# A change to a kernel

A Trainium2 kernel in raw Bass. Each change is traced through the code before it is run; then its result is given, and at the end why.

## The inputs

From the reference program:

~~~python
D_MODEL = 1024
BATCH = 1
SEQ = 256
DEPTH = 2
PLE_DIM = 256
ROPE_THETA = 500000.0
NORM_EPS = 1e-6
Q_BLOCK = 128
DA_HEADS = 4
DA_DQK = 64
DA_DV = 2 * DA_DQK
DA_ROT = DA_DQK // 4
SSD_HEADS = 8
SSD_HEADDIM = 64
SSD_DINNER = SSD_HEADS * SSD_HEADDIM
SSD_GROUPS = 2
SSD_DSTATE = 128
SSD_CONV = 4
SSD_CHUNK = 128
SSD_CONV_DIM = SSD_DINNER + 2 * SSD_GROUPS * SSD_DSTATE
GLA_HEADS = 4
GLA_DK = 64
GLA_DV = 128
GLA_GATE_RANK = 16
GLA_GATE_NORMALIZER = 16.0
GLA_CHUNK = 64
DA_WIDTH = DA_HEADS * DA_DV
GLA_WIDTH = GLA_HEADS * GLA_DV
MIX_WIDTH = DA_WIDTH + SSD_DINNER + GLA_WIDTH
D_FF = -(-8 * D_MODEL // (3 * 256)) * 256
IN_SIZES = (
    DA_HEADS * 2 * DA_DQK,
    DA_HEADS * 2 * DA_DQK,
    DA_WIDTH,
    SSD_DINNER,
    SSD_CONV_DIM,
    SSD_HEADS,
    GLA_HEADS * GLA_DK,
    GLA_HEADS * GLA_DK,
    GLA_WIDTH,
    GLA_WIDTH,
    GLA_GATE_RANK,
)
IN_COLS = sum(IN_SIZES)
IN_SPLITS = tuple(int(v) for v in np.cumsum(IN_SIZES)[:-1])
DEPTH_2 = 4
def setup_inputs(seed=0):
    out = dict(first_inputs(seed))
    for name, value in second_inputs(seed + 1).items():
        if name != "x":
            out[name + "_2"] = value
    return out
def setup_inputs(seed=0):
    import zlib
    import numpy as np
    out = dict(_drawn_inputs(seed))
    spreads = {}
    factors = {'da_q_norm': 5.793,
     'da_k_norm': 5.641,
     'da_lambda_q1': 4.074,
     'da_lambda_k2': 3.647,
     'da_sub_norm': 5.756,
     'ssd_conv_b': 2.928,
     'ssd_norm': 4.26,
     'gla_b_gate': 8.0,
     'gla_norm': 7.303,
     'ffn_norm': 3.312,
     'norm_gain_2': 7.431,
     'moba_qk_gain_2': 8.0,
     'swa_qk_gain_2': 8.0,
     'swa_sinks_2': 200.0}
    for name, (base, spread) in spreads.items():
        noise = np.random.default_rng([zlib.crc32(name.encode()), seed]).standard_normal(out[name].shape)
        drawn = base * np.exp(spread * noise) if base else spread * noise
        out[name] = __import__('jax').numpy.asarray(drawn.astype(out[name].dtype))
    for name, factor in factors.items():
        out[name] = (out[name] * factor).astype(out[name].dtype)
    return out
~~~

## The kernel

This version passes the check below. Parts that the changes do not touch are left out, as marked.

~~~python
import math
from contextlib import ExitStack
import numpy as np
import concourse.bass as bass
from concourse import mybir
F32 = mybir.dt.float32
F32R = mybir.dt.float32r
BF16 = mybir.dt.bfloat16
I32 = mybir.dt.int32
ALU = mybir.AluOpType
ACT = mybir.ActivationFunctionType
AX = mybir.AxisListType.X
P = 128
D = 1024
KT = D // P
S = 256
TT = S // P
FF = 2816
NF = FF // P
DEPTH = 2
DEPTH_2 = 4
EPS = 1e-6
BIG = 1.0e30
OFF_DA_Q, OFF_DA_K, OFF_DA_V = 0, 512, 1024
OFF_Z, OFF_X, OFF_B, OFF_C, OFF_DT = 1536, 2048, 2560, 2816, 3072
OFF_GQ, OFF_GK, OFF_GV, OFF_GG, OFF_LR = 3080, 3336, 3592, 4104, 4616
HEAD_SCALE = 64 ** -0.5
ADA_TILES = 6 * KT
TWO_PI_PARTS = (6.28125, 0.0019340515136718750, 1.2556659146e-06)
def constants():
# ... lines 31 to 37 left out
    def turn(half, width):
        m = np.zeros((P, P))
        for b in range(0, P, 64):
            for d in range(half):
                m[b + d + half, b + d] = -1.0
                m[b + d, b + d + half] = 1.0
        return m
# ... lines 45 to 50 left out
    keep = np.tile((np.arange(S) % 64 != 0) * 1.0, (P, 1))
# ... lines 52 to 56 left out
    inv = np.where(p % 64 < 16, inv1[p % 8], 0.0)[:, None]
    parts = dict(ident=ident, ones=ones, halves=halves, later=later, upto=upto, turn_da=turn(8, 16),
                 turn=turn(32, 64), causal=causal_neg, window=window_neg, past=past01, keep=keep,
                 tri64=tri64, cos2=cos2, sin2=sin2, inv=inv)
    at, cols = {}, 0
    for name, a in parts.items():
        at[name] = (cols, cols + a.shape[1])
        cols += a.shape[1]
    return np.concatenate([a.astype(np.float32) for a in parts.values()], 1), at
ATT_STEP = dict(v_copied=1, pv_done=1, y_ready=1, scores=2, qk_ready=1, y_high=1)
NORMED = dict(qk_sq=1, qk_ss=1, qk_rs=1, qk_n=1, qk_rot=1, negmax=2, exps=2)
KINDS = {
    "da": dict(ATT_STEP, **NORMED, p_ready=1, p_tr=1, pt_ready=1, y_sq=1, y_ss=1, y_rs=1, y_whole=1),
    "moba": dict(ATT_STEP, **NORMED, p_ready=2, p_tr=2, pt_ready=2),
    "swa": dict(ATT_STEP, **NORMED, p_ready=2, p_tr=2, pt_ready=2),
    "sb": dict(ATT_STEP, s_read=2, sb_log=2, sb_spm=2, sb_later=2, sb_la=2, sb_exp=2, pt_ready=2),
}
SSD = dict.fromkeys("""ssd_z ssd_conv ssd_u ssd_ln ssd_da ssd_act ssd_cum ssd_cumc ssd_xtok ssd_cb ssd_xe ssd_st
                       ssd_m ssd_stc ssd_y ssd_yg ssd_sq ssd_ss ssd_rs ssd_yn""".split(), 1) | dict(ssd_dif=2, ssd_dec=2)
GLA = dict.fromkeys("""gla_lr gla_pgk gla_u gla_ls gla_scan gla_ked gla_e gla_ev gla_dec gla_kee gla_tr gla_kt gla_att
                       gla_attm gla_states gla_st gla_o gla_sq gla_ss gla_rs gla_yn""".split(), 1)
ADA_SLOTS = 4
ADA_BLOCK = ADA_SLOTS * P
ADA_BLOCKS = 6 * D // ADA_BLOCK
SLOT_MIX, SLOT_PLE, SLOT_ADA, SLOT_FF, SLOT_SMALL = 0, 2, 4, 8, 11
N_SLOTS = 15
PART_DOWN = 4
PART_LAST = 2
def split_index(what, f):
    if what == "down":
        return 3 * f + (4 if f < NF - 1 else 2) if isinstance(f, int) else 3 * f + 4
    if isinstance(f, int) and f == 0:
        return 0 if what == "gate" else 1
    return 3 * f - (1 if what == "gate" else 0)
def segments(att, n):
    if att != "swa":
        return [(0, 1, None, True, True, True), (1, n - 1, None, True, True, True), (n - 1, n, None, True, False, False)]
    half = n // 2
    return [(0, 1, 0, True, False, True), (1, half - 1, 0, False, False, True), (half - 1, half, 0, False, True, True),
            (half, half + 1, 1, True, False, True), (half + 1, n - 1, 1, False, False, True),
            (n - 1, n, 1, False, False, False)]
def schedule():
    phases, at = [], {}
    def phase(kind, counts, **more):
        phases.append((kind, dict(at), more))
        for k, v in counts.items():
            at[k] = at.get(k, 0) + v
    def slots(base, uses):
        return {f"slot{base + n}": u for n, u in enumerate(uses)}
    def split(uses):
        return {f"{k}{n}": u for n, u in enumerate(uses) for k in ("slot", "high", "unit_done")}
    def norm(split="", **more):
        counts = dict(squares=4, sumsq=1, rstd=1)
        if split != "ffn" or more["stack"] == 1:
            counts.update(h_ready=KT)
        if more["gain"][0] == "two":
            counts.update(h_scaled=KT)
        if split:
            counts.update(h_high=KT, h_parts=KT)
        if split == "ffn":
            counts.update(w_high=2, **slots(SLOT_FF, [1, 1]))
        phase("norm", counts, split=split, **more)
    def attention(kind, n, **more):
        counts = {k: v * n for k, v in KINDS[kind].items()}
        counts.update(split([n] * 4))
        if kind == "swa":
            counts.update(extra1=2, extra2=2, slot1=2, high1=2, unit_done1=2, slot2=2, v_copied=2)
        counts.update(high2=0, unit_done2=0)
        phase("att", counts, att=kind, n=n, **more)
    def add(**more):
        phase("add", dict(x_ready=4, tiles_done=3), **more)
    def ffn(ada=None, **more):
        counts = dict(silu_ready=NF, mid=NF, mid_high=NF, mid_ready=NF, up_done=NF, down_done=NF,
                      w_high=3 * NF - 2, **slots(SLOT_FF, [NF - 1, NF - 1, NF]))
        if ada is not None:
            counts.update(ada_sums=ADA_BLOCKS, ada_stored=ADA_BLOCKS, **slots(SLOT_ADA, [ADA_BLOCKS] * ADA_SLOTS))
        start = dict(at)
        phase("ffn", counts, ada=ada, **more)
        return start
    phase("setup", dict(x_ready=4))
    for l in range(DEPTH):
        norm(gain=("attn", l), split="att", att="da", layer=l)
        if l == 0:
            phase("setup_2", {})
        attention("da", 4, layer=l)
        for g in range(2):
            phase("ssd", dict(SSD, **slots(SLOT_MIX, [1] * 8), **slots(SLOT_SMALL, [1])), layer=l, g=g)
        for g in range(2):
            phase("gla", dict(GLA, **slots(SLOT_MIX, [1] * 8), **slots(SLOT_SMALL + 1, [1])), layer=l, g=g)
        add(gate=None, last=("slot7", 1))
        norm(gain=("ffn", l), split="ffn", layer=l, stack=1)
        ada_at = ffn(ada=l, layer=l, stack=1)
        add(gate=None, last=("down_done", 0))
        phase("ada_units", {}, ada=l, start=ada_at)
        phase("ple", dict(ple_t=1, ple_tc=1, ple_s=KT, ple_d=KT, x_ready=4,
                          **slots(SLOT_SMALL + 2, [4] * 2), **slots(SLOT_PLE, [4] * 2)), layer=l, start=ada_at)
        phase("ada_end", {}, ada=l, start=ada_at)
    ada_at = None
    for l in range(DEPTH_2):
# ... lines 156 to 162 left out
        add(gate=(l, 2), last=("unit_done3", 0))
# ... lines 164 to 166 left out
        if ada is None:
            ada_at = None
        add(gate=(l, 5), last=("down_done", 0))
    phase("store", dict())
    return phases
def two_stacks(nc, a, table_dram, cols, out):
    phases = schedule()
    ctx = ExitStack()
    with ctx:
        ctx.enter_context(nc.allow_non_contiguous_dma(reason="small parameters"))
        def sb(name, shape, dt=F32):
            return ctx.enter_context(nc.sbuf_tensor(name, shape, dt))
# ... lines 179 to 223 left out
        sink_now = sb("sink_now", [P, 2])
        y_sb = sb("y_sb", [P, 512])
        y_hi = sb("y_hi", [P, 512], F32R)
        y_lo = sb("y_lo", [P, 512], F32R)
        ysq = sb("ysq", [P, 512])
        ada_part, ada_rows = qkc, ysq
        conv, xbc = (x_rows[:, n, :].rearrange("p (j s) -> p j s", j=4) for n in range(2))
        z_sb = sb("z_sb", [P, 2, S])
        dts = sb("dts", [P, 8, 8])
        cum = sb("cum", [P, 8])
        xe = sb("xe", [P, 4, 64])
        b_tok = sb("b_tok", [P, P])
        cbm = sb("cbm", [P, TT, P])
        dif, mt = (sqT[:, 4 * n:4 * n + 4, :].rearrange("p (t a) s -> p t (a s)", t=TT) for n in range(2))
        wend = sb("wend", [P, 4])
        wexp = sb("wexp", [P, 4])
        prev = sb("prev", [P, 256])
        silu_g = sb("silu_g", [P, 2, S])
        mid = sb("mid", [P, 2, S])
        mid_hi = sb("mid_hi", [P, 2, S], F32R)
        mid_lo = sb("mid_lo", [P, 2, S], F32R)
        h_hi = sb("h_hi", [P, KT, S], F32R)
        h_lo = sb("h_lo", [P, KT, S], F32R)
        w_hi = sb("w_hi", [P, PART_DOWN + 1, D], F32R)
        w_lo = sb("w_lo", [P, PART_DOWN + 1, D], F32R)
        attm = sb("attm", [P, 2, S])
        st_sb = pt[:, 0, :]
        zero = sb("zero", [1, 512], BF16)
        epst = sb("epst", [P, 1])
        acc = ctx.enter_context(nc.psum_tensor("acc", [P, KT, S], F32))
        bank = ctx.enter_context(nc.psum_tensor("bank", [P, 4, 512], F32))
        names = sorted({k for _, at, _ in phases for k in at if not k.startswith(("slot", "extra", "high", "unit_done"))})
        sem = {k: ctx.enter_context(nc.semaphore(k)) for k in names}
        slot_full = [ctx.enter_context(nc.semaphore(f"slot_full{n}")) for n in range(N_SLOTS)]
        slot_used = [ctx.enter_context(nc.semaphore(f"slot_used{n}")) for n in range(N_SLOTS)]
        slot_high = [ctx.enter_context(nc.semaphore(f"slot_high{n}")) for n in range(SLOT_FF)]
        unit_done = [ctx.enter_context(nc.semaphore(f"unit_done{n}")) for n in range(SLOT_FF)]
        loaded = ctx.enter_context(nc.semaphore("loaded"))
        x_loaded = ctx.enter_context(nc.semaphore("x_loaded"))
        p_loaded = ctx.enter_context(nc.semaphore("p_loaded"))
        consts_ready = ctx.enter_context(nc.semaphore("consts_ready"))
        params_turned = ctx.enter_context(nc.semaphore("params_turned"))
        params_ready = ctx.enter_context(nc.semaphore("params_ready"))
        x_turned = ctx.enter_context(nc.semaphore("x_turned"))
        rows_ready = ctx.enter_context(nc.semaphore("rows_ready"))
        small_ready = ctx.enter_context(nc.semaphore("small_ready"))
        small_exp = ctx.enter_context(nc.semaphore("small_exp"))
        cact_ready = ctx.enter_context(nc.semaphore("cact_ready"))
        rope_ready = ctx.enter_context(nc.semaphore("rope_ready"))
        reduced = ctx.enter_context(nc.semaphore("reduced"))
        stored = ctx.enter_context(nc.semaphore("stored"))
        def C(name, lo=0, hi=None):
            b, e = cols[name]
            return const[:, b + lo:(e if hi is None else b + hi)]
        def B(n, lo=0, hi=512):
            return bank[:, n, lo:hi]
        def per_head(ap, n):
            return ap.unsqueeze(2).broadcast_to([ap.shape[0], ap.shape[1], n])
        def per_tile(ap, n):
            return ap.unsqueeze(1).broadcast_to([ap.shape[0], n, ap.shape[1]])
        def gain_of(gain):
            if gain[0] == "attn":
                return pcol[:, 0, 8 * gain[1]:8 * gain[1] + 8]
            if gain[0] == "ffn":
                return pcol[:, 0, 16 + 8 * gain[1]:24 + 8 * gain[1]]
            return mod_gain[:, gain[1], gain[2], :]
        CONV_B, C_ROW, SSD_G = 96, 112, 120
        CONV_W, B_GATE, GLA_G, DA_SUB, DA_Q, DA_K, MOBA_G, SWA_G = 0, 64, 68, 70, 72, 74, 76, 78
        N_B = 80
        def qk_gains(kind, l):
            q, k = {"da": (DA_Q + l, DA_K + l), "moba": (MOBA_G, MOBA_G + 1), "swa": (SWA_G, SWA_G + 1)}[kind]
            return pcol[:, 1, q:q + 1], pcol[:, 1, k:k + 1]
        def rows(n, lo, hi):
            return prow[lo:hi, n, :]
        def over(ap, shape):
            return ap.unsqueeze(0).broadcast_to(shape)
        def twice(ap, rows_n):
            return ap.unsqueeze(1).broadcast_to([rows_n, 2, 64])
# ... lines 302 to 332 left out
        def _(sp):
            def unit(w, row_tiles, col, width=P):
                return w[0:row_tiles * P, bass.ds(col, width)].rearrange("(k p) c -> p k c", p=P)
            def mix_slot(n):
                return wslot[:, n, :].rearrange("p (k c) -> p k c", k=KT)
            def load(n, dst, src, uses):
                sp.wait_ge(slot_used[n], uses)
                sp.dma_start(dst, src).then_inc(slot_full[n], 16)
            def ada_unit(ada, n, col, need):
                src = a["ada_w_2"][ada][2 * P * n:2 * P * n + 2 * P, bass.ds(col, ADA_BLOCK)]
                load(SLOT_ADA + n, wslot[:, SLOT_ADA + n, :].rearrange("p (j c) -> p j c", j=2),
                     src.rearrange("(j p) c -> p j c", p=P), need)
            def att_weights(kind, l):
                if kind == "da":
                    return a["w_in"][l], a["w_out"][l], (OFF_DA_Q, OFF_DA_K, OFF_DA_V)
                return a[kind + "_w_in_2"][l // 3], a[kind + "_w_out_2"][l // 3], (0, D, D + P if kind == "swa" else 2 * D)
            def kv_load(w, n, kv, need):
                src = unit(w, KT, D + P * (n - 1) + 64 * kv, 64)
                sp.wait_ge(slot_used[n], need)
                for half in range(2):
                    sp.dma_start(mix_slot(n)[:, :, 64 * half:64 * half + 64], src).then_inc(slot_full[n], 16)
            def ffn_weights(ph):
                names = ("w_ffn_gate", "w_ffn_up", "w_ffn_down") if ph["stack"] == 1 else \
                    ("ffn_w_gate_2", "ffn_w_up_2", "ffn_w_down_2")
                return [a[n][ph["layer"]] for n in names]
            for kind, at, ph in phases:
# ... lines 359 to 413 left out
                elif kind == "ffn":
                    wg, wu, wd = ffn_weights(ph)
                    ada = ph["ada"]
                    g_s, u_s, d_s = SLOT_FF, SLOT_FF + 1, SLOT_FF + 2
                    def two_steps(cols, rows, need, acol, aneed):
                        for b in range(2):
                            if cols[b] is not None:
                                load(g_s, mix_slot(g_s), unit(wg, KT, cols[b]), need[b])
                                load(u_s, mix_slot(u_s), unit(wu, KT, cols[b]), need[2 + b])
                            load(d_s, wslot[:, d_s, :], wd[bass.ds(rows[b], P), :], need[4 + b])
                            if ada is not None:
                                for n in range(2 * b, 2 * b + 2):
                                    ada_unit(ada, n, acol, aneed[n])
                    base = [u[g_s], u[g_s], u[u_s], u[u_s], u[d_s], u[d_s]]
                    with sp.Fori(0, NF // 2 - 1) as i:
                        cols = [sp.snap((2 * i + b) * P + P) for b in range(2)]
                        rows = [sp.snap((2 * i + b) * P) for b in range(2)]
                        need = [sp.snap(2 * i + (base[n] + n % 2 + 1)) for n in range(6)]
                        acol = aneed = None
                        if ada is not None:
                            acol = sp.snap(i * ADA_BLOCK)
                            aneed = [sp.snap(i + u[SLOT_ADA + n] + 1) for n in range(ADA_SLOTS)]
                        two_steps(cols, rows, need, acol, aneed)
                    i = NF // 2 - 1
                    two_steps([(NF - 1) * P, None], [(NF - 2) * P, (NF - 1) * P],
                              [2 * i + base[n] + n % 2 + 1 for n in range(6)],
                              i * ADA_BLOCK, [i + u[SLOT_ADA + n] + 1 for n in range(ADA_SLOTS)])
# ... lines 441 to 458 left out
        def _(pe):
            for n in range(N_SLOTS):
                pe.sem_inc(slot_used[n], 1)
            def wk(n, k):
                return wslot[:, n, P * k:P * k + P]
            def feature_tile(n, dst, uses, at=None):
                pe.wait_ge(slot_full[n], uses)
                for k in range(KT):
                    if at is not None:
                        pe.wait_ge(sem["h_ready"], at + k + 1)
                    mm = pe.matmul(dst, wk(n, k), hT[:, k, :], start=(k == 0), stop=(k == KT - 1))
                mm.then_inc(slot_used[n], 1)
                return mm
            def token_tiles(n, dst, uses):
                pe.wait_ge(slot_full[n], uses)
                for t in range(TT):
                    for k in range(KT):
                        mm = pe.matmul(dst(t), hT[:, k, P * t:P * t + P], wk(n, k), start=(k == 0), stop=(k == KT - 1))
                mm.then_inc(slot_used[n], 1)
            def three(dst, w, cols, hi, lo, start, stop):
                pe.matmul(dst, w_hi[:, w, cols], hi, start=start, stop=False, skip_group_check=True)
                pe.matmul(dst, w_hi[:, w, cols], lo, start=False, stop=False, skip_group_check=True)
                return pe.matmul(dst, w_lo[:, w, cols], hi, start=False, stop=stop, skip_group_check=True)
            def ada_sum(at, block):
                s = SLOT_ADA + ADA_SLOTS - 1
                pe.wait_ge(slot_used[s], at.get(f"slot{s}", 0) + block + 2)
                pe.wait_ge(consts_ready, 1)
                for m in range(ADA_SLOTS):
                    mm = pe.matmul(B(3, m, m + 1), ada_rows[:, P * m:P * m + P], C("ones", 0, 1), start=True, stop=True)
                mm.then_inc(sem["ada_sums"], 1)
            def k_cols(k):
                return slice(P * k, P * k + P)
            def split_tile(n, part, dst, ready, first=None):
                pe.wait_ge(slot_used[n], ready)
                for k in range(KT):
                    if first is not None:
                        pe.wait_ge(sem["h_parts"], first + k + 1)
                    mm = three(dst, part, k_cols(k), h_hi[:, k, :], h_lo[:, k, :], k == 0, k == KT - 1)
                mm.then_inc(unit_done[n], 1)
            def split_out(part, last=False):
                for m in range(KT):
                    mm = three(acc[:, m, :], part, k_cols(m), y_hi[:, 0:S], y_lo[:, 0:S], False, False)
                    tile_added(mm, m, last)
                return mm
            def clear_acc():
                for m in range(4):
                    pe.matmul(acc[:, 2 * m:2 * m + 2, :].rearrange("p m s -> p (m s)"), zero[0:1, 0:P], zero[0:1, :],
                              start=True, stop=False, skip_group_check=True)
            def tile_added(mm, m, last):
                if last and m in (1, 3, 5):
                    mm.then_inc(sem["tiles_done"], 1)
            def add_out(n, y, last=False):
                for m in range(KT):
                    mm = pe.matmul(acc[:, m, :], wk(n, m), y, start=False, stop=False, skip_group_check=True)
                    tile_added(mm, m, last)
                mm.then_inc(slot_used[n], 1)
# ... lines 515 to 522 left out
            for n, rows in enumerate((P, N_B, 96, 96)):
                mm = pe.transpose(B(2, P * n, P * n + rows), prow[0:rows, n, :], const[0:rows, cols["ident"][0]:cols["ident"][0] + rows])
            mm.then_inc(params_turned, 1)
            def attention(ph, at):
# ... lines 527 to 529 left out
                normed = att != "sb"
                def proj_qk(i, ki, fresh, first):
                    h = g("h_parts") - KT if first else None
                    split_tile(0, 0, B(0, 0, 256), g("slot0") + i + 2, h)
                    if fresh:
                        split_tile(1, 1, B(0, 256, 512), g("slot1") + ki + 2)
                def scores(i):
                    pe.wait_ge(sem["qk_ready"], g("qk_ready") + i + 1)
                    pe.wait_ge(consts_ready, 1)
                    for hh in range(2):
                        r = slice(64 * hh, 64 * hh + 64)
                        if att == "sb":
                            pe.matmul(bank[:, 2 + hh, 0:256], qk[r, 256:384], qk[r, 0:256], start=True, stop=True)
                            mm = pe.matmul(bank[:, 2 + hh, 256:384], qk[r, 384:512], qk[r, 128:256], start=True, stop=True)
                        else:
                            pe.matmul(bank[:, 2 + hh, 0:128], qk[r, 0:128], qk[r, 256:384], start=True, stop=True)
                            mm = pe.matmul(bank[:, 2 + hh, 128:384], qk[r, 128:256], qk[r, 256:512], start=True, stop=True)
                        mm.then_inc(sem["scores"], 1)
# ... lines 548 to 563 left out
                def values(i, vi):
                    heads = 1 if att == "da" else 2
                    width = P // heads
                    pe.wait_ge(sem["v_copied"], g("v_copied") + vi + 1)
                    pe.wait_ge(sem["pt_ready"], g("pt_ready") + heads * i + heads)
                    pe.wait_ge(consts_ready, 1)
                    for hh in range(heads):
                        c = slice(width * hh, width * hh + width)
                        pe.matmul(bank[c, y_bank, 0:256], v_sb[:, 0, c], pt[:, hh, 0:256], start=True, stop=False)
                        mm = pe.matmul(bank[c, y_bank, 128:256], v_sb[:, 1, c], pt[:, hh, 256:384], start=False, stop=True)
                    mm.then_inc(sem["pv_done"], 1)
                def proj_v(i, t):
                    if t == 0:
                        loads = 32 if att == "swa" else 16
                        pe.wait_ge(slot_full[2], 16 * (g("slot2") + g("extra2")) + loads * (i + 1))
                        if isinstance(i, int):
                            pe.wait_ge(sem["h_ready"], g("h_ready"))
                    for k in range(KT):
                        mm = pe.matmul(B(1, 256 + P * t, 384 + P * t), hT[:, k, P * t:P * t + P], wk(2, k),
                                       start=(k == 0), stop=(k == KT - 1))
                    if t == 1:
                        mm.then_inc(slot_used[2], 1)
                def norm_sums(i, width):
                    pe.wait_ge(sem["qk_sq"], g("qk_sq") + i + 1)
                    pe.matmul(B(2, 0, width), C("halves"), sq2[:, 0:width], start=True, stop=True).then_inc(sem["qk_ss"], 1)
                def out_sums(i):
                    pe.wait_ge(sem["y_sq"], g("y_sq") + i + 1)
                    pe.matmul(B(2, 0, 256), C("ones"), ysq[:, 0:256], start=True, stop=True).then_inc(sem["y_ss"], 1)
                def out(i, last=False):
                    pe.wait_ge(slot_used[3], g("slot3") + i + 2)
                    pe.wait_ge(sem["y_ready"], g("y_ready") + i + 1)
                    split_out(PART_DOWN, last).then_inc(unit_done[3], 1)
# ... lines 596 to 644 left out
            for kind, at, ph in phases:
# ... lines 646 to 656 left out
                elif kind == "ssd":
# ... lines 658 to 696 left out
                    for h in range(4):
                        j, r = h // 2, slice(64 * (h % 2), 64 * (h % 2) + 64)
                        for t in range(TT):
                            mm = pe.matmul(bank[r, 2, 256 * j + P * t:256 * j + P * t + P], xdt[:, t, h, :],
# ... lines 701 to 715 left out
                elif kind == "gla":
# ... lines 717 to 738 left out
                    for c in range(4):
                        t, r = c // 2, slice(64 * (c % 2), 64 * (c % 2) + 64)
                        for hh in range(2):
                            d = slice(64 * hh, 64 * hh + 64)
                            mm = pe.matmul(bank[r, hh, P * t + r.start:P * t + r.stop], qk[d, 256 + 64 * c:320 + 64 * c],
                                           qk[d, 64 * c:64 * c + 64], start=True, stop=True)
                    mm.then_inc(sem["gla_att"], 1)
                    pe.wait_ge(sem["gla_kt"], g("gla_kt") + 1)
                    for c in range(3):
                        t, r = c // 2, slice(64 * (c % 2), 64 * (c % 2) + 64)
                        for hh in range(2):
                            d = slice(64 * hh, 64 * hh + 64)
                            dst = bank[d, 3, 0:P] if c == 1 else bank[d, 2, 256 + 64 * c:384 + 64 * c]
                            mm = pe.matmul(dst, qkn[r, P * t + d.start:P * t + d.stop], v_sb[r, t, P * hh:P * hh + P],
# ... lines 753 to 757 left out
                    for hh in range(2):
                        d = slice(64 * hh, 64 * hh + 64)
                        for t in range(TT):
                            pe.matmul(bank[:, hh, 256 + P * t:384 + P * t], v_sb[:, t, P * hh:P * hh + P], attm[:, hh, P * t:P * t + P],
                                      start=True, stop=False)
                            for c in ((1,) if t == 0 else (2, 3)):
                                mm = pe.matmul(bank[:, hh, 256 + 64 * c:320 + 64 * c], st[d, P * (c - 1):P * c],
                                               qk[d, 64 * c:64 * c + 64], start=False, stop=(c != 2))
                    mm.then_inc(sem["gla_o"], 1)
                    pe.wait_ge(sem["gla_sq"], g("gla_sq") + 1)
                    pe.matmul(B(2), C("ones"), ysq[:, :], start=True, stop=True).then_inc(sem["gla_ss"], 1)
                    pe.wait_ge(sem["gla_yn"], g("gla_yn") + 1)
                    for j in range(2):
                        pe.wait_ge(slot_full[6 + j], full(6 + j))
                        add_out(6 + j, y_sb[:, 256 * j:256 * j + 256], last=(gg == 1 and j == 1))
                elif kind == "ffn":
                    ada = ph["ada"]
                    def up(f, b, first=False):
                        for n in range(2):
                            s = SLOT_FF + n
                            pe.wait_ge(slot_used[s], g(f"slot{s}") + f + 1)
                            for k in range(KT):
                                if first and n == 0:
                                    pe.wait_ge(sem["h_parts"], g("h_parts") - KT + k + 1)
                                mm = three(B(b, 256 * n, 256 * n + 256), 2 * b + n, slice(P * k, P * k + P),
                                           h_hi[:, k, :], h_lo[:, k, :], k == 0, k == KT - 1)
                        mm.then_inc(sem["up_done"], 1)
                    def down(f, b, part=PART_DOWN, last=False):
                        s = SLOT_FF + 2
                        pe.wait_ge(slot_used[s], g(f"slot{s}") + f + 2)
                        pe.wait_ge(sem["mid_ready"], g("mid_ready") + f + 1)
                        for m in range(KT):
                            mm = three(acc[:, m, :], part, slice(P * m, P * m + P), mid_hi[:, b, :], mid_lo[:, b, :],
                                       False, False)
                            tile_added(mm, m, last)
                        mm.then_inc(sem["down_done"], 1)
                    def two_chunks(i, block):
                        up(2 * i + 1, 1)
                        if block is not None and ada is not None:
                            ada_sum(at, block)
                        down(2 * i, 0)
                        up(2 * i + 2, 0)
                        down(2 * i + 1, 1)
                    up(0, 0, first=True)
                    two_chunks(0, None)
                    with pe.Fori(1, NF // 2 - 1) as i:
                        two_chunks(i, i - 1)
                    up(NF - 1, 1)
                    if ada is not None:
                        ada_sum(at, NF // 2 - 2)
                    down(NF - 2, 0)
                    down(NF - 1, 1, PART_LAST, last=True)
                    if ada is not None:
                        ada_sum(at, NF // 2 - 1)
                elif kind == "ada_end":
                    if at.get("ple_d"):
# ... lines 814 to 852 left out
        def _(act):
            act.dma_start(x_rows[:, :, :], a["x"][0].rearrange("(t p) d -> p t d", p=P)).then_inc(x_loaded, 16)
            act.dma_start(const[:, :], table_dram).then_inc(x_loaded, 16)
            for dst, src in loads:
                act.dma_start(dst, src).then_inc(loaded, 16)
            def copy(dst, src):
                return act.activation(dst, src, ACT.Copy)
            def inverse_root(dst, src, n):
                act.activation(dst, src, ACT.Ln, scale=1.0 / n, bias=epst[:, 0:1])
                act.drain()
                return act.activation(dst, dst, ACT.Exp, scale=-0.5)
            def log_one_plus_exp(tmp, src, scale=1.0):
                act.activation(tmp, src, ACT.Abs, scale=scale)
                act.drain()
                act.activation(tmp, tmp, ACT.Exp, scale=-1.0)
                act.drain()
                return act.activation(tmp, tmp, ACT.Ln, bias=1.0)
            def load_p(l):
                act.dma_start(p_rows[:, :, :], a["p"][l, 0].rearrange("(t p) d -> p t d", p=P)).then_inc(p_loaded, 16)
            LN_EXP = "natural_log_exp_and_others"
            act.wait_ge(x_turned, 1)
            load_p(0)
            def mix_high(n, part, loads):
                act.wait_ge(slot_full[n], loads)
                copy(w_hi[:, part, :], wslot[:, n, :]).then_inc(slot_high[n], 1)
            def unit_loads(at, att, n, i):
                return 16 * (at.get(f"slot{n}", 0) + at.get(f"extra{n}", 0)) + (32 if att == "swa" and n == 1 else 16) * (i + 1)
            def attention(ph, at):
# ... lines 881 to 884 left out
                def whole(i, prior, kv, fresh, new_kv, more):
                    ki = i if kv is None else kv
                    width = 512 if fresh else 256
                    if i is not None:
                        last = 1 if fresh else 0
                        act.wait_ge(unit_done[last], g(f"unit_done{last}") + (ki if fresh else i) + 1)
                        if att == "sb":
                            copy(qk[:, :], B(0)).then_inc(sem["qk_ready"], 1)
                        else:
                            act.activation(sq2[:, 0:width], B(0, 0, width), ACT.Square).then_inc(sem["qk_sq"], 1)
                    if prior is not None:
                        for hh in range(heads):
# ... lines 897 to 899 left out
                            else:
                                act.wait_ge(sem["p_tr"], g("p_tr") + heads * prior + hh + 1)
                                copy(pt[:, hh, :], bank[:, 2 + hh, 0:384]).then_inc(sem["pt_ready"], 1)
                    if i is not None and att != "sb":
                        act.wait_ge(sem["qk_ss"], g("qk_ss") + i + 1)
                        inverse_root(rs2[:, 0:width], B(2, 0, width), 64).then_inc(sem["qk_rs"], 1)
                    if prior is not None:
# ... lines 907 to 909 left out
                        else:
                            copy(y_hi[:, 0:256], B(3, 0, 256)).then_inc(sem["y_high"], 1)
                    if i is not None and fresh:
                        act.wait_ge(slot_used[2], g("slot2") + ki + 2)
                        copy(v_sb[:, :, 0:P], B(1, 256, 512).rearrange("p (t d) -> p t d", t=TT)).then_inc(sem["v_copied"], 1)
                    if prior is not None and att == "da":
                        act.wait_ge(sem["y_ss"], g("y_ss") + prior + 1)
# ... lines 917 to 921 left out
                    if prior is not None and att == "da":
                        act.wait_ge(sem["y_whole"], g("y_whole") + prior + 1)
                        copy(y_hi[:, 0:256], y_sb[:, 0:256]).then_inc(sem["y_high"], 1)
                    if i is None:
                        return
# ... lines 927 to 950 left out
            def high(n, part, loads):
                act.wait_ge(slot_full[n], loads)
                copy(w_hi[:, part, :], wslot[:, n, :]).then_inc(sem["w_high"], 1)
            for kind, at, ph in phases:
                g = lambda k: at.get(k, 0)
                if kind == "norm":
# ... lines 957 to 969 left out
                    if ph["split"]:
                        gain = ph["gain"]
                        for k in range(KT):
                            if gain[0] == "two":
                                act.wait_ge(sem["h_scaled"], g("h_scaled") + k + 1)
                                c = 24 * gain[2] + k
                                ins = act.activation(h_hi[:, k, :], sqT[:, k, :], ACT.Identity, bias=mod[:, gain[1], c:c + 1])
                            else:
                                act.wait_ge(sem["h_ready"], g("h_ready") + k + 1)
                                ins = copy(h_hi[:, k, :], hT[:, k, :])
                            ins.then_inc(sem["h_high"], 1)
                elif kind == "setup_2":
# ... lines 982 to 987 left out
                    act.wait_ge(params_ready, 1)
                    act.activation(c_act[:, :], pcol[:, 0, C_ROW:SSD_G], ACT.Silu).then_inc(cact_ready, 1)
                    act.preload_act_table_set(LN_EXP)
                elif kind == "att":
                    attention(ph, at)
                elif kind == "ssd":
# ... lines 994 to 999 left out
                    act.wait_ge(sem["ssd_conv"], g("ssd_conv") + 1)
                    act.activation(xbc[:, :, :], conv[:, :, :], ACT.Silu).then_inc(sem["ssd_act"], 1)
                    act.preload_act_table_set(LN_EXP)
                    act.wait_ge(sem["ssd_dif"], g("ssd_dif") + 1)
# ... lines 1004 to 1007 left out
                    act.activation(ce[:, :], B(1), ACT.Exp).then_inc(sem["ssd_dec"], 1)
                    act.preload_act_table(ACT.Silu)
                    act.wait_ge(slot_used[5], g("slot5") + 2)
                    act.activation(z_sb[:, :, :], B(0).rearrange("p (j s) -> p j s", j=2), ACT.Silu).then_inc(sem["ssd_z"], 1)
                    act.preload_act_table_set(LN_EXP)
                    act.wait_ge(sem["ssd_yg"], g("ssd_yg") + 1)
# ... lines 1014 to 1016 left out
                elif kind == "gla":
                    act.wait_ge(slot_used[SLOT_SMALL + 1], g(f"slot{SLOT_SMALL + 1}") + 2)
                    copy(qkc[0:16, 0:256], bank[0:16, 3, 0:256]).then_inc(sem["gla_lr"], 1)
                    act.wait_ge(sem["gla_u"], g("gla_u") + 1)
                    log_one_plus_exp(sm[:, 1, 0:256], sm[:, 0, 0:256]).then_inc(sem["gla_ls"], 1)
                    act.wait_ge(sem["gla_scan"], g("gla_scan") + 1)
                    act.activation(sq2[:, 0:256], rs2[:, 0:256], ACT.Exp, scale=1.0 / 16)
                    act.activation(sq2[:, 256:512], rs2[:, 0:256], ACT.Exp, scale=-1.0 / 16)
                    act.wait_ge(sem["gla_ked"], g("gla_ked") + 1)
                    act.activation(qkn[:, 256:512], rs2[:, 256:512], ACT.Exp, scale=1.0 / 16).then_inc(sem["gla_e"], 1)
                    act.wait_ge(slot_used[3], g("slot3") + 2)
                    copy(v_sb[:, :, :], B(1).rearrange("p (t d) -> p t d", t=TT))
                    act.wait_ge(slot_used[5], g("slot5") + 2)
                    act.activation(silu_g[:, :, :], B(2).rearrange("p (j s) -> p j s", j=2), ACT.Silu).then_inc(sem["gla_ev"], 1)
                    act.preload_act_table_set(LN_EXP)
                    act.wait_ge(sem["gla_o"], g("gla_o") + 1)
                    act.activation(ysq[:, :].rearrange("p (j s) -> p j s", j=2), bank[:, 0:2, 256:512], ACT.Square)\
                       .then_inc(sem["gla_sq"], 1)
                    act.wait_ge(sem["gla_ss"], g("gla_ss") + 1)
                    inverse_root(rs2[:, :], B(2), P).then_inc(sem["gla_rs"], 1)
                elif kind == "ffn":
                    act.preload_act_table(ACT.Silu)
                    def step(f, b, more=True, first=False):
                        if more:
                            for n in range(2):
                                s = SLOT_FF + n
                                high(s, 2 * (1 - b) + n, 16 * (g(f"slot{s}") + f + 1))
                        act.wait_ge(sem["up_done"], g("up_done") + f + 1)
                        act.activation(silu_g[:, b, :], B(b, 0, 256), ACT.Silu).then_inc(sem["silu_ready"], 1)
                        if not first and more:
                            act.wait_ge(sem["down_done"], g("down_done") + f)
                        high(SLOT_FF + 2, PART_DOWN if more else PART_LAST, 16 * (g(f"slot{SLOT_FF + 2}") + f + 1))
                        act.wait_ge(sem["mid"], g("mid") + f + 1)
                        copy(mid_hi[:, b, :], mid[:, b, :]).then_inc(sem["mid_high"], 1)
                    step(0, 0, first=True)
                    step(1, 1)
                    with act.Fori(1, NF // 2 - 1) as i:
                        for b in range(2):
                            step(2 * i + b, b)
                    step(NF - 2, 0)
                    step(NF - 1, 1, more=False)
                elif kind == "ple":
                    act.wait_ge(sem["ple_t"], g("ple_t") + 1)
                    if ph["layer"] + 1 < DEPTH:
                        load_p(ph["layer"] + 1)
                    copy(qk[:, :], B(2)).then_inc(sem["ple_tc"], 1)
                    act.preload_act_table(ACT.Sigmoid)
                    with act.Fori(0, KT // 2) as i:
                        for b in range(2):
                            s = SLOT_PLE + b
                            act.wait_ge(slot_used[s], g(f"slot{s}") + i + 2)
                            act.activation(silu_g[:, b, :], B(2 * b, 0, 256), ACT.Sigmoid)\
                               .then_inc(sem["ple_s"], 1)
        @block.vector
        def _(dve):
            def stt(out, x, scalar, y, op0=ALU.mult, op1=ALU.mult):
                return dve.scalar_tensor_tensor(out=out, in0=x, scalar=scalar, in1=y, op0=op0, op1=op1)
# ... lines 1074 to 1084 left out
            def low_of(n, part, count):
                dve.wait_ge(slot_high[n], count)
                dve.tensor_tensor(w_lo[:, part, :], wslot[:, n, :], w_hi[:, part, :], ALU.subtract)\
                   .then_inc(slot_used[n], 1)
            def attention(ph, at):
# ... lines 1090 to 1125 left out
                def out_low(i):
                    dve.wait_ge(sem["y_high"], g("y_high") + i + 1)
                    dve.tensor_tensor(y_lo[:, 0:256], y_sb[:, 0:256] if att == "da" else B(3, 0, 256), y_hi[:, 0:256],
                                      ALU.subtract).then_inc(sem["y_ready"], 1)
                def end_da(i):
                    dve.wait_ge(sem["y_rs"], g("y_rs") + i + 1)
                    stt(y_sb[:, 0:256], B(1, 0, 256), da_gain[:, l:l + 1], rs[:, :]).then_inc(sem["y_whole"], 1)
# ... lines 1133 to 1136 left out
                    def next_low():
                        mix_low(0, 0, i + 1)
                        if new_kv:
                            mix_low(1, 1, ki + 1)
# ... lines 1141 to 1209 left out
            def ada_unit(at, ada, i, n, waits):
                s = SLOT_ADA + n
                for j in range(2):
# ... lines 1213 to 1219 left out
                    else:
                        if k == KT - 1 and waits:
                            ada_store(at, ada, i - 1)
                        last = stt((ada_rows if k == KT - 1 else ada_part)[:, :], w, c, ada_part[:, :], ALU.mult, ALU.add)
                last.then_inc(slot_used[s], 1)
            def ada_store(at, ada, block):
                dve.wait_ge(sem["ada_sums"], at.get("ada_sums", 0) + block + 1)
                c = ADA_SLOTS * block
                dve.tensor_tensor(mod[:, ada, bass.ds(c, ADA_SLOTS)], B(3, 0, ADA_SLOTS),
                                  ada_bias[:, ada // 2, bass.ds(48 * (ada % 2) + c, ADA_SLOTS)], ALU.add)\
                   .then_inc(sem["ada_stored"], 1)
            def low(n, part, count):
                dve.wait_ge(sem["w_high"], count)
                dve.tensor_tensor(w_lo[:, part, :], wslot[:, n, :], w_hi[:, part, :], ALU.subtract).then_inc(slot_used[n], 1)
            for kind, at, ph in phases:
                g = lambda k: at.get(k, 0)
                if kind == "norm":
# ... lines 1237 to 1247 left out
                    def h_low(k):
                        dve.wait_ge(sem["h_high"], g("h_high") + k + 1)
                        if shifted:
                            ins = stt(h_lo[:, k, :], sqT[:, k, :], shift(k), h_hi[:, k, :], ALU.add, ALU.subtract)
                        else:
                            ins = dve.tensor_tensor(h_lo[:, k, :], hT[:, k, :], h_hi[:, k, :], ALU.subtract)
                        ins.then_inc(sem["h_parts"], 1)
                    for k in range(KT + 2):
                        if k < KT:
# ... lines 1257 to 1384 left out
                elif kind == "gla":
# ... lines 1386 to 1424 left out
                    dve.drain()
                    dve.tensor_tensor(two(y_sb[:, :]), two(y_sb[:, :]), silu_g[:, :, :], ALU.mult).then_inc(sem["gla_yn"], 1)
                elif kind == "add":
                    name, freed = ph["last"]
                    done = slot_used[int(name[4:])] if name[:4] == "slot" else \
                        unit_done[int(name[9:])] if name[:4] == "unit" else sem[name]
                    for q in range(4):
                        if q < 3:
                            dve.wait_ge(sem["tiles_done"], g("tiles_done") + q + 1)
                        else:
                            dve.wait_ge(done, g(name) + freed)
                        if ph["gate"] is None:
                            last = dve.tensor_tensor(xT[:, 2 * q:2 * q + 2, :], xT[:, 2 * q:2 * q + 2, :],
                                                     acc[:, 2 * q:2 * q + 2, :], ALU.add)
                        else:
                            l, part = ph["gate"]
                            for m in (2 * q, 2 * q + 1):
                                last = stt(xT[:, m, :], acc[:, m, :], mod[:, l, 8 * part + m:8 * part + m + 1], xT[:, m, :],
                                           ALU.mult, ALU.add)
                        last.then_inc(sem["x_ready"], 1)
                elif kind == "ffn":
                    ada = ph["ada"]
                    def step(f, b, i, more=True, waits=True):
                        count = g("w_high") - 1
                        if more:
                            for n, what in enumerate(("gate", "up")):
                                low(SLOT_FF + n, 2 * (1 - b) + n, count + split_index(what, f + 1))
                        dve.wait_ge(sem["silu_ready"], g("silu_ready") + f + 1)
                        dve.tensor_tensor(mid[:, b, :], silu_g[:, b, :], B(b, 256, 512), ALU.mult).then_inc(sem["mid"], 1)
                        low(SLOT_FF + 2, PART_DOWN if more else PART_LAST, count + split_index("down", f))
                        dve.wait_ge(sem["mid_high"], g("mid_high") + f + 1)
                        dve.tensor_tensor(mid_lo[:, b, :], mid[:, b, :], mid_hi[:, b, :], ALU.subtract).then_inc(sem["mid_ready"], 1)
                        if ada is not None:
                            for n in range(2 * b, 2 * b + 2):
                                ada_unit(at, ada, i, n, waits)
                    for b in range(2):
                        step(b, b, 0, waits=False)
                    with dve.Fori(1, NF // 2 - 1) as i:
                        for b in range(2):
                            step(2 * i + b, b, i)
                    step(NF - 2, 0, NF // 2 - 1)
                    step(NF - 1, 1, NF // 2 - 1, more=False)
                elif kind == "ada_units":
                    ada_store(ph["start"], ph["ada"], ADA_BLOCKS - 2)
                    for n in range(ADA_SLOTS):
                        ada_unit(ph["start"], ph["ada"], ADA_BLOCKS - 1, n, False)
                elif kind == "ada_end":
                    ada = ph["ada"]
                    ada_store(ph["start"], ada, ADA_BLOCKS - 1)
                    dve.drain()
# ... lines 1475 to 1478 left out
                elif kind == "ple":
                    with dve.Fori(0, KT // 2) as i:
                        for b in range(2):
                            s = SLOT_SMALL + 2 + b
                            dve.wait_ge(slot_used[s], g(f"slot{s}") + i + 2)
                            dve.wait_ge(sem["ple_s"], 2 * i + (g("ple_s") + b + 1))
                            dve.tensor_tensor(sqT[:, bass.ds(2 * i + b, 1), :], silu_g[:, b:b + 1, :], bank[:, 2 * b + 1:2 * b + 2, 0:256],
                                              ALU.mult).then_inc(sem["ple_d"], 1)
                    dve.drain()
# ... lines 1488 to 1495 left out
_INS = """x p positions attn_norm w_in da_q_norm da_k_norm da_lambda_q1 da_lambda_k1 da_lambda_q2 da_lambda_k2
# ... lines 1497 to 1500 left out
def kernel(**inputs):
# ... lines 1502 to 1507 left out
    for name in _INS:
        v = _np.ascontiguousarray(inputs[name])
        arrays[f"in_{name}_dram"] = v
        aps[name] = nc.dram_tensor(f"in_{name}_dram", v.shape, _mybir.dt.from_np(v.dtype), kind="ExternalInput").ap()
    table, cols = constants()
    table_dram = nc.inline_tensor(table, "table").ap()
    out = nc.dram_tensor("out_0_dram", (1, S, D), _mybir.dt.float32, kind="ExternalOutput").ap()
    two_stacks(nc, aps, table_dram, cols, out)
    r = _run(nc, [arrays], core_ids=[0])
    return r.results[0]["out_0_dram"]
~~~

## The check

Each version is built for the chip and then run in the instruction-level simulator with its race detector on. The run must end, and the outputs must be finite and agree with the reference within bounds. A version can fail by a data race, a semaphore race, a deadlock, NaN or inf, wrong values, a read of memory that it has not written, or a refusal by the build. The simulator fills memory that was never written with NaN and refuses most reads of bytes that still belong to an earlier tile.

## Change 1, to the kernel above

~~~diff
--- before.py
+++ after.py
@@ -126,7 +126,7 @@
     def add(**more):
         phase("add", dict(x_ready=4, tiles_done=3), **more)
     def ffn(ada=None, **more):
-        counts = dict(silu_ready=NF, mid=NF, mid_high=NF, mid_ready=NF, up_done=NF, down_done=NF,
+        counts = dict(gate_low=NF, gate_sum=NF, silu_ready=NF, mid=NF, mid_high=NF, mid_ready=NF, up_done=NF, down_done=NF,
                       w_high=3 * NF - 2, **slots(SLOT_FF, [NF - 1, NF - 1, NF]))
         if ada is not None:
             counts.update(ada_sums=ADA_BLOCKS, ada_stored=ADA_BLOCKS, **slots(SLOT_ADA, [ADA_BLOCKS] * ADA_SLOTS))
@@ -242,8 +242,8 @@
         mid = sb("mid", [P, 2, S])
         mid_hi = sb("mid_hi", [P, 2, S], F32R)
         mid_lo = sb("mid_lo", [P, 2, S], F32R)
-        h_hi = sb("h_hi", [P, KT, S], F32R)
-        h_lo = sb("h_lo", [P, KT, S], F32R)
+        h_parts = sb("h_parts", [P, KT, 2, S], F32R)
+        h_hi, h_lo = h_parts[:, :, 0, :], h_parts[:, :, 1, :]
         w_hi = sb("w_hi", [P, PART_DOWN + 1, D], F32R)
         w_lo = sb("w_lo", [P, PART_DOWN + 1, D], F32R)
         attm = sb("attm", [P, 2, S])
@@ -479,6 +479,10 @@
                 pe.matmul(dst, w_hi[:, w, cols], hi, start=start, stop=False, skip_group_check=True)
                 pe.matmul(dst, w_hi[:, w, cols], lo, start=False, stop=False, skip_group_check=True)
                 return pe.matmul(dst, w_lo[:, w, cols], hi, start=False, stop=stop, skip_group_check=True)
+            def two_halves(n, w, cols, parts, start, stop):
+                pe.matmul(B(n, 0, 256), w_lo[:, w, cols], parts[:, 0, :], start=start, stop=False, skip_group_check=True)
+                return pe.matmul(B(n), w_hi[:, w, cols], parts.rearrange("p a s -> p (a s)"), start=False, stop=stop,
+                                 skip_group_check=True)
             def ada_sum(at, block):
                 s = SLOT_ADA + ADA_SLOTS - 1
                 pe.wait_ge(slot_used[s], at.get(f"slot{s}", 0) + block + 2)
@@ -776,11 +780,16 @@
                         for n in range(2):
                             s = SLOT_FF + n
                             pe.wait_ge(slot_used[s], g(f"slot{s}") + f + 1)
+                            if n == 1 and not first:
+                                pe.wait_ge(sem["mid"], g("mid") + f)
                             for k in range(KT):
                                 if first and n == 0:
                                     pe.wait_ge(sem["h_parts"], g("h_parts") - KT + k + 1)
-                                mm = three(B(b, 256 * n, 256 * n + 256), 2 * b + n, slice(P * k, P * k + P),
-                                           h_hi[:, k, :], h_lo[:, k, :], k == 0, k == KT - 1)
+                                if n == 0:
+                                    mm = two_halves(b, 2 * b, k_cols(k), h_parts[:, k, :, :], k == 0, k == KT - 1)
+                                else:
+                                    mm = three(B(2, 0, 256), 2 * b + 1, k_cols(k),
+                                               h_hi[:, k, :], h_lo[:, k, :], k == 0, k == KT - 1)
                         mm.then_inc(sem["up_done"], 1)
                     def down(f, b, part=PART_DOWN, last=False):
                         s = SLOT_FF + 2
@@ -1042,7 +1051,9 @@
                                 s = SLOT_FF + n
                                 high(s, 2 * (1 - b) + n, 16 * (g(f"slot{s}") + f + 1))
                         act.wait_ge(sem["up_done"], g("up_done") + f + 1)
-                        act.activation(silu_g[:, b, :], B(b, 0, 256), ACT.Silu).then_inc(sem["silu_ready"], 1)
+                        copy(mid[:, b, :], B(b, 256, 512)).then_inc(sem["gate_low"], 1)
+                        act.wait_ge(sem["gate_sum"], g("gate_sum") + f + 1)
+                        act.activation(silu_g[:, b, :], silu_g[:, b, :], ACT.Silu).then_inc(sem["silu_ready"], 1)
                         if not first and more:
                             act.wait_ge(sem["down_done"], g("down_done") + f)
                         high(SLOT_FF + 2, PART_DOWN if more else PART_LAST, 16 * (g(f"slot{SLOT_FF + 2}") + f + 1))
@@ -1449,8 +1460,10 @@
                         if more:
                             for n, what in enumerate(("gate", "up")):
                                 low(SLOT_FF + n, 2 * (1 - b) + n, count + split_index(what, f + 1))
+                        dve.wait_ge(sem["gate_low"], g("gate_low") + f + 1)
+                        dve.tensor_tensor(silu_g[:, b, :], mid[:, b, :], B(b, 0, 256), ALU.add).then_inc(sem["gate_sum"], 1)
                         dve.wait_ge(sem["silu_ready"], g("silu_ready") + f + 1)
-                        dve.tensor_tensor(mid[:, b, :], silu_g[:, b, :], B(b, 256, 512), ALU.mult).then_inc(sem["mid"], 1)
+                        dve.tensor_tensor(mid[:, b, :], silu_g[:, b, :], B(2, 0, 256), ALU.mult).then_inc(sem["mid"], 1)
                         low(SLOT_FF + 2, PART_DOWN if more else PART_LAST, count + split_index("down", f))
                         dve.wait_ge(sem["mid_high"], g("mid_high") + f + 1)
                         dve.tensor_tensor(mid_lo[:, b, :], mid[:, b, :], mid_hi[:, b, :], ALU.subtract).then_inc(sem["mid_ready"], 1)
~~~

### Trace

1. The hunks in order.
 - `schedule`/`ffn`: adds `gate_low=NF, gate_sum=NF`, two semaphores counted to 22 per ffn phase.
 - SBUF: `h_hi` and `h_lo` become views of one `h_parts` tensor [P, 8, 2, 256] in F32R.
 - PE helper `two_halves`: one 256-column matmul and one 512-column matmul into bank n.
 - PE `up`: the gate goes through `two_halves` into bank b; up goes to `B(2, 0, 256)`; a new wait on `mid`.
 - ACT `step`: copies `B(b, 256, 512)` to `mid[:, b, :]`, waits `gate_sum`, runs Silu in place on `silu_g`.
 - DVE `step`: waits `gate_low`, adds `mid` and `B(b, 0, 256)` into `silu_g`, and multiplies with `B(2, 0, 256)`.

2. Names and space. `h_parts` holds 8*2*256*4 = 16 KiB per partition, as the two old tensors did together. A semaphore is also named "h_parts"; does the shared name clash? The kernel already has both `sb("mid", ...)` and a semaphore `mid`, so tensor and semaphore names coexist. `names` collects keys from each phase's `at`; the new keys appear there after the first ffn phase, so both semaphores exist. Roughly 150 semaphores stand against the 256 on the core, of which some are reserved.

3. Views. `h_hi[:, k, :]` is `h_parts[:, k, 0, :]`, contiguous over 256 elements. The printed writers (`copy(h_hi[:, k, :], ...)`, `h_low`) index it that way. For the 512-wide operand, `parts.rearrange("p a s -> p (a s)")` is contiguous because a steps 256. The Trainium skill's TensorE page allows a moving operand of 128×512 for all dtypes, and one bank holds 512 fp32 outputs. Sizes are legal.

4. Accumulation in `two_halves`. At k=0 the first matmul has start=True on columns 0–255 with `w_lo`·`h_hi`. The second has start=False over 0–511. Does 256–511 pick up an earlier chunk's values? The Trainium skill's PSUM page says a first matmul clears the bits of the whole 2 KiB bank on the quadrants written, whichever bytes it writes. M is 128, so all quadrants are cleared. Columns 0–255 then accumulate `w_hi`·`h_hi`, and 256–511, with clear bits, are overwritten by `w_hi`·`h_lo`. For k=1..7 everything adds. The sum of halves is lo·hi + hi·hi + hi·lo, the same three products as `three`. No other group opens in bank b during this one, since up now goes to bank 2. Values hold.

5. Operand readiness on PE. At f=0, n=0 waits `h_parts` k+1, which follows `h_low(k)` and therefore `h_high`; both halves of tile k are ready. `slot_used` at g+f+1 follows `low`, which follows `w_high`; `w_hi` and `w_lo` of that part are written. Part numbers 2b and 2b+1 are unchanged.

6. Bank 2 between chunks. up(f) with n=1 waits `mid` ≥ g+f, the increment of step f−1, whose multiply is the reader of `B(2, 0, 256)`. For up(1): g+1, step 0. For up(10): g+10, step 9. For up(21): g+21, step 20. up(0) skips the wait; by then all `h_parts` of the norm have been met on PE in n=0, and those come late on DVE after the norm's sums and earlier reads. `ada_sum` uses bank 3, not 2. At the end, `down(NF - 1)` waits `mid_ready` of step 21, later on DVE than its multiply, so the ple phase's later PE writes of bank 2 are ordered.

7. Bank b reuse. up(f) rewrites the bank read in step f−2 by the ACT copy and the DVE add. PE order is up(0), up(1), down(0), up(2), down(1), up(3), down(2), and so on, so up(2) follows down(0) and up(3) follows down(1). down(f−2) waits `mid_ready` of f−2; on DVE that follows the add, which waited `gate_low`. Both reads precede. Within a step, ACT's read of bank b ends before `gate_low`, and DVE's read of the same bank starts after it, so no ACT/DVE bank collision occurs. Meanwhile PE fills bank 1−b, or waits before bank 2.

8. `mid[:, b, :]` as scratch. At step f ACT overwrites what step f−2 left. Could DVE's `mid_lo` subtract of f−2 still be reading? ACT first waits `up_done` g+f+1; up(f) follows down(f−2) on PE, which waited `mid_ready` of f−2, incremented by that very subtract. ACT's own `mid_hi` read had to complete before that subtract via `mid_high`. DVE then overwrites `mid` after `silu_ready`; its own read finished at `gate_sum`, on which the Silu waited. The next ACT read waits `mid`. Every pair is ordered.

9. `silu_g[:, b, :]`. DVE writes it at f; step f−2's Silu was seen through `silu_ready`, and the f−2 multiply was seen through `mid`→`mid_high`. ACT's in-place Silu waits `gate_sum`, and DVE's multiply waits `silu_ready`. Same-engine read-after-write on DVE is thus covered by a semaphore. Earlier users in gla and ple were consumed by DVE itself, and what orders those reads before the new write is its `tiles_done` waits, which follow PE's wait on `gla_yn`, and the drain after the ple loop.

10. Operand rules. The add has `mid` in SBUF and one PSUM input; the multiply has `silu_g` and one PSUM input. The VectorE limit of one PSUM tensor input holds. ACT reads fp32 PSUM and writes fp32 SBUF. Copy belongs to the filler functions present in every table set, so Silu stays loaded.

11. Can the new waits close a cycle? First trips: ACT step 0 stages f=1 weights, waits up(0), copies. DVE step 0 makes `w_lo` for f=1, adds, ACT does Silu, DVE does mid(0). That frees up(1), n=1. None of it needs up(1). Then down(0) needs `mid_ready` 1, whose ACT part has `first=True` and no `down_done` wait. up(2) needs mid(1); ACT step 1 reaches that Silu before its own wait for down(0), and down(0) precedes up(2) on PE.

12. Middle trip, i=5: up(11) needs mid(10); ACT step 10's Silu comes before its `down_done` wait for down(9), which PE issued before up(11). `ada_sum(4)` then needs slot 7's use from block 4, made in DVE step 9. The body of `ada_unit` is partly left out, but the printed store sits at `k == KT - 1`, reached at most after mid of its step, and `ada_sum(i-1)` lies behind up(2i+1), which needs only mid(2i). Even a store in step 2i would come after that mid. Last trip: up(21) needs mid(20), then down(20) and down(21) proceed. No cycle appears.

13. Counts: DVE alone increments `gate_sum` and `mid`, ACT alone `gate_low`, 22 per phase, matching the schedule; threshold f+1 with base g works in all layers.

14. Weighing: the riskiest access is bank 2 shared by consecutive chunks, closed by `pe.wait_ge(sem["mid"], g("mid") + f)`; next is the start=False upper half, closed by the bank-wide clear. Hidden uses of `h_hi` remain unseen. The forecast is a pass.

Verdict before the run: it passes the check (chance of passing: 90 in 100).

### Result

The version passed the check. It also gave the right result on a Trainium2 chip.

## Why change 1 passed

A near version failed with a data race:

~~~text
PsumBankConflict: PSUM bank conflict (core 0): DVE READ(bank) and the earlier PE WRITE(bank) both use PSUM bank 6, partitions 0-31, and nothing orders them: the earlier instruction is PE instruction #966 and engine DVE is only synchronized with PE instructions through #938.
Prior Instruction I-2251 :  PE Matmult out=[dt.float32@bank_set+1280:[[2048, 128], [1, 256]]] in=[dt.float32r@h_parts_set+1536:[[4096, 128], [1, 256]], dt.float32r@w_lo_set+3456:[[5120, 128], [1, 128]]] start_tensor_calc=False stop_tensor_calc=False tile_size=(128, 128) tile_position=(0, 0) 
[cut]
~~~

From that version to this one:

~~~diff
--- before.py
+++ after.py
@@ -781,4 +781,6 @@
                             s = SLOT_FF + n
                             pe.wait_ge(slot_used[s], g(f"slot{s}") + f + 1)
+                            if n == 1 and not first:
+                                pe.wait_ge(sem["mid"], g("mid") + f)
                             for k in range(KT):
                                 if first and n == 0:
@@ -787,5 +789,5 @@
                                     mm = two_halves(b, 2 * b, k_cols(k), h_parts[:, k, :, :], k == 0, k == KT - 1)
                                 else:
-                                    mm = three(B(2, 256 * b, 256 * b + 256), 2 * b + 1, k_cols(k),
+                                    mm = three(B(2, 0, 256), 2 * b + 1, k_cols(k),
                                                h_hi[:, k, :], h_lo[:, k, :], k == 0, k == KT - 1)
                         mm.then_inc(sem["up_done"], 1)
@@ -1462,5 +1464,5 @@
                         dve.tensor_tensor(silu_g[:, b, :], mid[:, b, :], B(b, 0, 256), ALU.add).then_inc(sem["gate_sum"], 1)
                         dve.wait_ge(sem["silu_ready"], g("silu_ready") + f + 1)
-                        dve.tensor_tensor(mid[:, b, :], silu_g[:, b, :], B(2, 256 * b, 256 * b + 256), ALU.mult).then_inc(sem["mid"], 1)
+                        dve.tensor_tensor(mid[:, b, :], silu_g[:, b, :], B(2, 0, 256), ALU.mult).then_inc(sem["mid"], 1)
                         low(SLOT_FF + 2, PART_DOWN if more else PART_LAST, count + split_index("down", f))
                         dve.wait_ge(sem["mid_high"], g("mid_high") + f + 1)
~~~

The riskiest place is bank 2, now written by every chunk's up product and read by DVE's multiply. What holds it is `pe.wait_ge(sem["mid"], g("mid") + f)` before the n=1 matmuls: up(1) waits for step 0's multiply, up(21) for step 20's.

The near version lacked that wait and used `B(2, 256 * b, 256 * b + 256)`. Its message fits up(1): `bank_set+1280` is 1024+256, bank 2 from column 256; `w_lo_set+3456` is part 3, k=3; `h_parts_set+1536` is the k=3 `h_hi`. PSUM bank 6 is `bank`'s bank 2 if `acc` fills the first four banks. #966 is 28 past #938; counting matmuls alone, 16 for the gate and 12 for up reach it, so #938 would end up(0). The DVE reader is not named; likely it is step 0's multiply on columns 0–255.

The columns are disjoint, yet the bank and quadrant are the same. The message and the Trainium skill's PSUM page agree that this pair must be ordered. In the kernel before the change, up sat in bank b beside its gate, so consecutive chunks used different banks, and `mid_ready` followed the reads before bank b was rewritten.

The gate's upper half survives because `start` clears the bits of the whole bank, the PSUM page's rule. The chip run also gave the right result.

The trace in hindsight. Step 6 decided it: it found bank 2 shared by consecutive chunks and closed it with the `mid` wait, the line whose absence the near version's conflict shows. Steps 4 and 7 to 9 closed the half-bank accumulation and the scratch use of `mid` and `silu_g`.

Step 6's remark on up(0), "late on DVE after the norm's sums and earlier reads", rests partly on left-out norm lines, and step 12's place for the ada store on the partly left-out `ada_unit`. The pass does not prove either statement, but it shows that no race or deadlock arose there in the simulator, and that no unseen use of `h_hi`, step 14's doubt, broke the check.

To carry over. When an edit moves a per-chunk matmul output from alternating PSUM banks into one shared bank, check that each chunk's first write waits for the previous chunk's read by another engine; separate columns of the bank do not replace that wait.
